# A change to a kernel

A Trainium2 kernel in raw Bass. Each change is traced through the code before it is run; then its result is given, and at the end why.

## The inputs

From the reference program:

~~~python
D_MODEL = 1024
BATCH = 1
SEQ = 1024
DEPTH = 1
MIX_WIDTH = D_MODEL
RWKV_WIDTH = MIX_WIDTH // 2
RWKV_HEAD_DIM = 64
RWKV_HEADS = RWKV_WIDTH // RWKV_HEAD_DIM
RWKV_DECAY_LORA = 64
RWKV_AAA_LORA = 64
RWKV_GATE_LORA = 128
RWKV_GN_EPS = 64e-5
GLA_WIDTH = MIX_WIDTH - RWKV_WIDTH
GLA_HEADS = 4
GLA_DV = GLA_WIDTH // GLA_HEADS
GLA_DK = GLA_DV // 2
GLA_KEY_WIDTH = GLA_HEADS * GLA_DK
GLA_GATE_LORA = 16
GLA_GATE_TEMP = 16.0
GLA_CHUNK = 64
CONV_WIDTH = 3
PLE_DIM = 256
D_FF = -(-8 * D_MODEL // (3 * 256)) * 256
NORM_EPS = 1e-6
RWKV_SPLITS = (RWKV_WIDTH, 2 * RWKV_WIDTH, 3 * RWKV_WIDTH,
               3 * RWKV_WIDTH + 2 * RWKV_DECAY_LORA,
               3 * RWKV_WIDTH + 2 * RWKV_DECAY_LORA + RWKV_AAA_LORA)
RWKV_IN_WIDTH = RWKV_SPLITS[-1] + RWKV_GATE_LORA
GLA_SPLITS = (2 * GLA_KEY_WIDTH + GLA_WIDTH, 2 * GLA_KEY_WIDTH + 2 * GLA_WIDTH)
GLA_IN_WIDTH = GLA_SPLITS[-1] + 2 * GLA_GATE_LORA
IN_WIDTH = RWKV_IN_WIDTH + GLA_IN_WIDTH
GRID_W = 64
def setup_inputs(seed=0):
    out = dict(first_inputs(seed))
    for name, value in second_inputs(seed + 1).items():
        if name != "x":
            out[name + "_2"] = value
    return out
def setup_inputs(seed=0):
    import zlib
    import numpy as np
    out = dict(_drawn_inputs(seed))
    spreads = {}
    factors = {'rwkv_ln_b': 5.857,
     'gla_a_up': 3.0,
     'ple_gate_b': 8.0,
     'ctx_2': 6.264,
     'c_ctx_2': 3.003,
     'b_ada_2': 3.407,
     'norm1_g_2': 8.0,
     'norm2_g_2': 22.074,
     'dw_bias_2': 36.919,
     'conv_ln_g_2': 51.803,
     'conv_ln_b_2': 47.371,
     'rpb_2': 25.1,
     'final_g_2': 21.769}
    for name, (base, spread) in spreads.items():
        noise = np.random.default_rng([zlib.crc32(name.encode()), seed]).standard_normal(out[name].shape)
        drawn = base * np.exp(spread * noise) if base else spread * noise
        out[name] = __import__('jax').numpy.asarray(drawn.astype(out[name].dtype))
    for name, factor in factors.items():
        out[name] = (out[name] * factor).astype(out[name].dtype)
    return out
~~~

## The kernel

This version passes the check below. Parts that the changes do not touch are left out, as marked.

~~~python
import math
from contextlib import ExitStack
import numpy as np
import concourse.bass as bass
from concourse import mybir
F32 = mybir.dt.float32
F32R = mybir.dt.float32r
ALU = mybir.AluOpType
ACTF = mybir.ActivationFunctionType
AX = mybir.AxisListType
PART = 128
TOK = 1024
# ... lines 13 to 15 left out
CH = 64
NBLK = TOK // PART
RW = 512
RPAIR = 4
LANES = 2 * RPAIR
LEVELS = 6
GPAIR = 2
GLEV = LEVELS + 1
# ... lines 24 to 28 left out
GRID = 64
# ... lines 30 to 36 left out
def constants():
    c = {}
    f = np.float32
    c["ident"] = np.eye(PART, dtype=f)
# ... lines 41 to 49 left out
    for d in range(2):
        pos = (t % CH) if d == 0 else (CH - 1 - t % CH)
        ps, pq = pos[:, None], pos[None, :]
        for lev in range(1, GLEV):
            w = 2 ** (lev - 1)
            mid = (pq // (2 * w)) * 2 * w + w
            m = np.where(pq >= mid, (ps >= mid) & (ps <= pq), (ps > pq) & (ps < mid))
            g[d, :, lev] = m & same
# ... lines 58 to 61 left out
    tt = np.arange(CH)
    m = np.zeros((CH, 2, 2, CH), f)
    m[:, 0, 0] = tt[:, None] < tt[None, :]
    m[:, 0, 1] = tt[:, None] <= tt[None, :]
    m[:, 1, 0] = tt[:, None] > tt[None, :]
    m[:, 1, 1] = tt[:, None] >= tt[None, :]
    c["gram_mask"] = np.tile(m.reshape(CH, -1), (2, 1))
    lm = np.zeros((CH, LEVELS, 2, CH), f)
    gm = np.zeros((CH, 2, GLEV, CH), f)
    for d in range(2):
        pos = tt if d == 0 else CH - 1 - tt
        gm[:, d, 0] = np.eye(CH)
        for lev in range(LEVELS):
            w = 2 ** lev
            blk = pos // (2 * w)
            late = (pos % (2 * w)) >= w
            lm[:, lev, d] = (blk[:, None] == blk[None, :]) & late[:, None] & ~late[None, :]
            gm[:, d, lev + 1] = (blk[:, None] == blk[None, :]) & ~late[:, None] & late[None, :]
    c["lev_mask"] = np.tile(lm.reshape(CH, -1), (2, 1))
    c["gla_mask"] = np.tile(gm.reshape(CH, -1), (2, 1))
    c["stack_eye"] = np.tile(np.eye(CH, dtype=f), (2, 1))
# ... lines 83 to 134 left out
    def __call__(self, make, after=None, mark=None, chain=None):
# ... lines 136 to 148 left out
    def start(self, queue, out, in_, after=None):
# ... lines 150 to 209 left out
class Kernel:
    def __init__(self, nc, ins, out, only=None, dumps=None):
        self.nc, self.i, self.out = nc, ins, out
        self.p = Prog(nc)
        self.only, self.dumps, self.made = only, dumps or {}, 0
# ... lines 215 to 224 left out
    def sb(self, stack, name, shape, dt=F32):
        self.made = self.made + 1
        return stack.enter_context(self.nc.sbuf_tensor(f"{name}_{self.made}", shape, dt))
# ... lines 228 to 237 left out
    def setup(self, stack):
# ... lines 239 to 256 left out
        nt = -(-c.n // PART)
        self.cols = self.sb(stack, "cols", [PART, nt * PART])
        self.ident = self.sb(stack, "ident", [PART, PART])
        self.ones = self.sb(stack, "ones", [PART, PART])
        self.st = self.sb(stack, "small", [PART, 3, 64])
        self.t_misc.start(p.sp, self.ident[:], i["k_ident"])
        p.dve(lambda e: e.memset(self.ones[:], 1.0))
        with ExitStack() as tmp:
            rows = self.sb(tmp, "rows", [PART, nt, PART])
# ... lines 266 to 269 left out
            for t in range(nt):
                done = p.pe(lambda e: e.transpose(self.ps[:, 0, t * PART:(t + 1) * PART], rows[:, t, :],
                                                  self.ident[:]), after=self.t_misc.here(), mark=True)
            p.dve(lambda e: e.tensor_copy(self.cols[:], self.ps[:, 0, 0:nt * PART]), after=done)
# ... lines 274 to 276 left out
    def gemm(self, weights, kc, groups, nb, rhs, evac, after=None, tokens=TOK, m=PART, split=False, start=None):
# ... lines 278 to 280 left out
        slot = [w[:, 0:kc * nb * m].rearrange("p (c n) -> p c n", c=kc) for w in self.w]
# ... lines 282 to 289 left out
        def compute(g, s):
            loaded = self.t_w[s].here()
            for b in range(nb):
                pair = (s * nb + b) % 2
# ... lines 294 to 301 left out
                free[pair] = evac(g, b, bank, done) if split else evac(g * nb + b, bank, done)
# ... lines 303 to 317 left out
        if turns:
# ... lines 319 to 321 left out
            free[0] = free[1] = [d.counter.here() for k in left.values() for d in flat_list(k)]
# ... lines 323 to 327 left out
    def in_two_parts(self, high, low, x, after=None):
        p = self.p
        rounded = p.act(lambda e: e.activation(high, x, ACTF.Copy), after=after)
        return [rounded, p.dve(lambda e: e.tensor_tensor(low, x, high.bitcast(F32), ALU.subtract), after=rounded)]
    def fused_mlp(self, stack, nblk, ups, down, x, activate, add):
        p = self.p
        nb = len(ups(0))
        wide = nb * D
# ... lines 336 to 363 left out
        def up(s):
            for b in range(nb):
                pair = b if nb == 2 else s
# ... lines 367 to 373 left out
                if b == nb - 1:
# ... lines 375 to 389 left out
        def run(matmuls, n):
            for _ in range(n):
                next(matmuls)
        def step(g, s, more_up=True, more_load=True, more_down=True):
            ups_left, downs = up(s), add_down(1 - s)
            run(ups_left, HEAD_START)
            for n in range(DC):
                run(downs, 6)
                run(ups_left, (nb * DC * 6 - HEAD_START) // DC)
# ... lines 399 to 416 left out
        run(up(0), nb * DC * 6)
        turns = (nblk - 4) // 2
        before = [d for v in now.values() for d in v]
# ... lines 420 to 434 left out
    def token_sums(self, src, sel, col, after, tokens=TOK):
        p = self.p
        nb = tokens // PART
        p.pe.wait(after)
        for t in range(nb):
            done = p.pe(lambda e: e.matmul(self.ps[:, 4, col + 2 * t:col + 2 * t + 2], src[:, t * PART:(t + 1) * PART], sel,
                                           start=True, stop=True), mark=(t == nb - 1))
        return done
    def rsqrt_small(self, n, after, op0, c0, op1=None, c1=None):
# ... lines 444 to 453 left out
    def over_channels(self, cols, tmp, after, bank=6):
        p = self.p
        nb, heads = cols.shape[1], cols.shape[2]
        w = PART // heads
        wide = tmp[:, 0:nb * PART].rearrange("p (b h w) -> p b h w", b=nb, h=heads)
        src = cols.unsqueeze(3).to_broadcast([PART, nb, heads, w])
        m = p.dve(lambda e: e.tensor_copy(wide, src), after=[after, p.pe.counter.here()])
        p.pe.wait(m)
        for t in range(nb):
            done = p.pe(lambda e: e.transpose(self.ps[:, bank + t // 4, (t % 4) * PART:(t % 4 + 1) * PART], tmp[:, t * PART:(t + 1) * PART],
                                              self.ident[:]), mark=(t == nb - 1))
        return done
    def rms_inverse(self, x, nblk, width, inv, tmp, tokens=TOK, eps=1e-6):
        p = self.p
        nb = tokens // PART
# ... lines 469 to 475 left out
        sums = self.token_sums(inv, self.ones[:, 0:2], 0, [sq, added, start], tokens)
        m = self.rsqrt_small(2 * nb, sums, ALU.mult, 1.0 / width, ALU.add, eps)
        y = self.st[:, 1, 0:2 * nb].rearrange("p (b two) -> p b two", two=2)[:, :, 0:1]
        done = self.over_channels(y, tmp[:, 0, :] if nb * PART <= tokens else None, m)
        nh = -(-tokens // HALF)
        tw = min(tokens, HALF)
        done = p.act(lambda e: e.activation(inv.rearrange("p (h t) -> p h t", h=nh), self.ps[:, 6:6 + nh, 0:tw], ACTF.Copy), after=done)
# ... lines 483 to 499 left out
    def load_x(self, xn, stack):
# ... lines 501 to 504 left out
        def turn(t, last):
            got = self.t_in.start(p.sp, row[:], x[t], after=p.pe.counter.here())
            p.pe.wait([got, p.dve.counter.here()])
            for c in range(DC):
                done = p.pe(lambda e: e.transpose(self.ps[:, c // 4, (c % 4) * PART:(c % 4 + 1) * PART],
                                                  row[:, c * PART:(c + 1) * PART], self.ident[:]), mark=(c == DC - 1))
# ... lines 511 to 521 left out
    def gla(self, xn, ycat):
# ... lines 523 to 529 left out
        with ExitStack() as gs:
# ... lines 531 to 546 left out
            def conv_evac(n, bank, done):
                parity[0] ^= 1
                z, o = zp[parity[0]], cv[parity[0]]
                free = p.act(lambda e: e.activation(z[:, 1:TOK + 1].rearrange("p (h t) -> p h t", h=2), bank, ACTF.Copy),
# ... lines 551 to 565 left out
            def alo_evac(n, bank, done):
                return [p.act(lambda e: e.activation(alo[:].rearrange("p (h t) -> p h t", h=2), bank[0:32], ACTF.Copy), after=done)]
            self.gemm(lambda g: w_in[:, 3392:3424], DC, 1, 1, lambda k, h: xn[:, k, h * HALF:(h + 1) * HALF], alo_evac, None, m=32)
            p.act(lambda e: e.activation(qkv[:, 0:2, :], qkv[:, 0:2, :], ACTF.Copy, scale=CH ** -0.5))
# ... lines 570 to 573 left out
            abb = bass_rep(ab[:], NBLK)
# ... lines 575 to 579 left out
            m = p.dve(lambda e: e.tensor_tensor(la[:], la[:], lb[:], ALU.subtract), after=a)
# ... lines 581 to 583 left out
        with ExitStack() as ls:
# ... lines 585 to 590 left out
            Kb = self.sb(ls, "g_Kb", [PART, 4, GLEV + 1, PART])
            VT = self.sb(ls, "g_VT", [PART, 4, PART])
# ... lines 593 to 597 left out
            S = self.sb(ls, "g_S", [PART, 4, PART])
            self.t_misc.start(p.sp, gsum[:].rearrange("p a b c -> p (a b c)"), i["k_gsum"])
            self.t_misc.start(p.sp, mask[:].rearrange("p a b c -> p (a b c)"), i["k_gla_mask"])
            for t in (Qe, Kb, Pb, S):
                p.dve(lambda e: e.memset(t[:], 0.0))
            p.dve(lambda e: e.memset(ycat[:, 4:8, :], 0.0))
# ... lines 604 to 606 left out
            DIRS, HS, L = range(2), [slice(0, 64), slice(64, 128)], [slice(0, 2), slice(2, 4)]
            def turn(t, last):
# ... lines 609 to 612 left out
                made = [None, None]
                for d in DIRS:
                    for pr in range(2):
# ... lines 616 to 618 left out
                        made[d] = act(lambda e: e.activation(E[:, 2 * d + pr, 1:GSLOT, :].rearrange("p a b -> p (a b)"),
# ... lines 620 to 622 left out
                for sub in range(2):
                    where = [(t * PART + sub * CH, sub), (t * -PART + (7 * PART + (1 - sub) * CH), 1 - sub)]
                    qd, kd, ke, vd, tr, sc, tv = ([None, None] for _ in range(7))
                    for d in DIRS:
# ... lines 627 to 629 left out
                        vd[d] = act(lambda e: e.activation(VT[:, L[d]].rearrange("p l (h t) -> p (l h) t", h=2), qkv[:, 4:8, W], ACTF.Copy),
                                    after=end[d], chain=False)
                        for q_ in (dve, pool):
                            q_.wait([end[d], made[d]])
                        for H in HS:
                            ke[d] = pool(lambda e: e.tensor_tensor(Kb[H, L[d], GLEV, H], qkv[H, 2:4, W], eu[H, :, GLEV + 1], ALU.mult), chain=False)
                        for H in HS:
                            qe = pool(lambda e: e.tensor_tensor(Qe[H, L[d], H], qkv[H, 0:2, W], eu[H, :, GLEV], ALU.mult), chain=False)
                        qd[d] = [qe, dve(lambda e: e.tensor_tensor(Qs[:, L[d]], rep_mid(qkv[:, 0:2, W], GLEV), eu[:, :, 0:GLEV], ALU.mult), chain=False)]
                        for H in HS:
                            kd[d] = dve(lambda e: e.tensor_tensor(Kb[H, L[d], 0:GLEV, H], rep_mid(qkv[H, 2:4, W], GLEV), eu[H, :, 0:GLEV], ALU.mult),
                                        chain=False)
                    for d in DIRS:
                        pe.wait([ke[d], vd[d], end[d]])
                        for l in range(2):
                            pe(lambda e: e.transpose(ps[:, 4 * d, l * PART:(l + 1) * PART], Kb[:, 2 * d + l, GLEV, :], self.ident[:]))
                        for l in range(2):
                            tr[d] = pe(lambda e: e.transpose(ps[:, 4 * d, 256 + l * PART:256 + (l + 1) * PART], VT[:, 2 * d + l, :], self.ident[:]),
                                       mark=(l == 1))
                        act(lambda e: e.activation(KeT[:, L[d]].rearrange("p a b -> p (a b)"), ps[:, 4 * d, 0:256], ACTF.Copy), after=tr[d], chain=False)
                        tv[d] = act(lambda e: e.activation(VP[:, L[d]].rearrange("p a b -> p (a b)"), ps[:, 4 * d, 256:512], ACTF.Copy), chain=False)
                    for d in DIRS:
                        pe.wait([qd[d], kd[d]])
                        for l in range(2):
                            for v in range(GLEV):
                                sc[d] = pe(lambda e: e.matmul(ps[:, 4 * d + 1 + l, v * CH:(v + 1) * CH], Kb[:, 2 * d + l, v, :], Qs[:, 2 * d + l, v, :],
                                                              start=True, stop=True), mark=(l == 1 and v == GLEV - 1))
                    pc, pb, oo, ss, sm = ([None, None] for _ in range(5))
                    for d in DIRS:
                        m = dve(lambda e: e.tensor_tensor(SM[:, L[d]].rearrange("p l v t -> p l (v t)"), ps[:, 4 * d + 1:4 * d + 3, 0:GLEV * CH],
                                                          bass_rep(mask[:, d].rearrange("p v t -> p (v t)"), 2), ALU.mult), after=sc[d], chain=False)
                        pc[d] = dve(lambda e: e.tensor_reduce(Pc[:, L[d]], SM[:, L[d]].rearrange("p l v t -> p l t v"), AX.X, ALU.add), after=m,
                                    chain=False)
                        for H in HS:
                            pb[d] = act(lambda e: e.activation(Pb[H, L[d], H], Pc[H, L[d]], ACTF.Copy), after=pc[d], chain=False)
                    for d in DIRS:
# ... lines 666 to 670 left out
                        for l in range(2):
                            at = ps[:, 4 * d + 3, l * PART:(l + 1) * PART]
                            pe(lambda e: e.matmul(at, VP[:, 2 * d + l, :], Pb[:, 2 * d + l, :], start=True, stop=False))
                            oo[d] = pe(lambda e: e.matmul(at, S[:, 2 * d + l, :], Qe[:, 2 * d + l, :], start=False, stop=True), mark=(l == 1))
                        yv = ycat[:, 4:8, bass.ds(where[d][0], CH)]
                        y = dve(lambda e: e.tensor_tensor(yv, yv, ps[:, 4 * d + 3, 0:256].rearrange("p (a t) -> p a t", t=CH), ALU.add), after=oo[d])
                        m = dve(lambda e: e.tensor_tensor(S[:, L[d]], S[:, L[d]], rep_last(E[:, L[d], GLEV, last_tok:last_tok + 1], PART), ALU.mult),
                                chain=False)
                        m = dve(lambda e: e.tensor_tensor(S[:, L[d]], S[:, L[d]], ps[:, 4 * d + 3, 256:512].rearrange("p (a b) -> p a b", a=2), ALU.add),
# ... lines 680 to 683 left out
        self.dump("d_glao", ycat[:, 4:8, :])
        with ExitStack() as ps_:
            inv = self.sb(ps_, "g_inv", [PART, TOK])
            tmp = self.sb(ps_, "g_tmp", [PART, 2, TOK])
            for h in range(4):
                self.rms_inverse(lambda c: ycat[:, 4 + h, :], 1, PART, inv[:], tmp)
                p.dve(lambda e: e.scalar_tensor_tensor(out=ycat[:, 4 + h, :], in0=ycat[:, 4 + h, :], scalar=self.col("gla_norm"),
                                                       in1=inv[:], op0=ALU.mult, op1=ALU.mult))
                p.dve(lambda e: e.tensor_tensor(ycat[:, 4 + h, :], ycat[:, 4 + h, :], gate[:, h, :], ALU.mult))
            p.meet()
        st.close()
    def rwkv(self, xn, ycat):
# ... lines 696 to 702 left out
        with ExitStack() as gs:
# ... lines 704 to 712 left out
            def shifted(par, bank, done, mu, dst, rows=PART):
                z, s = zp[par], sh[par]
                free = p.act(lambda e: e.activation(z[0:rows, 1:TOK + 1].rearrange("p (h t) -> p h t", h=2), bank[0:rows], ACTF.Copy),
                             after=[done, p.dve.counter.here()])
                p.dve(lambda e: e.tensor_tensor(s[0:rows], z[0:rows, 0:TOK], z[0:rows, 2:TOK + 2], ALU.add), after=free)
                p.dve(lambda e: e.scalar_tensor_tensor(out=s[0:rows], in0=s[0:rows], scalar=0.5, in1=z[0:rows, 1:TOK + 1],
                                                       op0=ALU.mult, op1=ALU.subtract))
# ... lines 720 to 746 left out
        with ExitStack() as gs:
# ... lines 748 to 757 left out
            t2 = self.sb(gs, "r_t2", [PART, TOK])
# ... lines 759 to 779 left out
            t12, freed = (t1, t2), [None, None]
            for c in range(4):
                kk, k = kb[:, c, :], rkv[:, 4 + c, :]
                p.dve(lambda e: e.tensor_scalar(kk, k, self.col("rwkv_k_k", c), None, ALU.mult))
                sq = p.dve(lambda e: e.tensor_tensor(t12[c % 2][:], kk, kk, ALU.mult), after=freed[c % 2])
                freed[c % 2] = sums = self.token_sums(t12[c % 2], hsel[:], 16 * c, sq)
            m = self.rsqrt_small(64, sums, ALU.max, 1e-24)
            for c in range(4):
                kk, bb, k = kb[:, c, :], kb[:, 4 + c, :], rkv[:, 4 + c, :]
                spread = self.over_channels(self.st[:, 1, 16 * c:16 * c + 16].rearrange("p (b h) -> p b h", h=2), t2, m)
# ... lines 790 to 795 left out
                p.dve(lambda e: e.tensor_tensor(kk.rearrange("p (h t) -> p h t", h=2), kk.rearrange("p (h t) -> p h t", h=2),
                                                self.ps[:, 6:8, :], ALU.mult), after=spread)
# ... lines 798 to 802 left out
        self.rwkv_scan(rkv, kb, ycat, sg_dram)
        self.dump("d_ry", ycat[:, 0:4, :])
        with ExitStack() as gs:
# ... lines 806 to 811 left out
            t2 = self.sb(gs, "r_u2", [PART, TOK])
# ... lines 813 to 815 left out
            self.t_misc.start(p.sp, gup[:], i["rwkv_g_up"][0])
            self.t_misc.start(p.sp, sglo[:], lo_dram[2])
            p.meet(self.t_misc.here())
            two = lambda x: x.rearrange("p (h t) -> p h t", h=2)
            def head_sum(src, base, after):
                for h in range(2):
                    done = p.pe(lambda e: e.matmul(self.ps[:, base + h, :], hones[:], src[:, h * HALF:(h + 1) * HALF], start=True, stop=True),
                                after=after, mark=(h == 1))
                return done
            t12, freed = (t1, t3), [None, None]
            for c in range(4):
                y = ycat[:, c, :]
                done = head_sum(y, 2 * (c % 2), p.dve.counter.here())
                p.dve(lambda e: e.scalar_tensor_tensor(out=two(y), in0=self.ps[:, 2 * (c % 2):2 * (c % 2) + 2, :], scalar=-1.0 / 64, in1=two(y),
                                                       op0=ALU.mult, op1=ALU.add), after=done)
                sq = p.dve(lambda e: e.tensor_tensor(t12[c % 2][:], y, y, ALU.mult), after=freed[c % 2])
                freed[c % 2] = sums = self.token_sums(t12[c % 2], hsel[:], 16 * c, sq)
            m = self.rsqrt_small(64, sums, ALU.mult, 1.0 / 64, ALU.add, 64e-5)
            for c in range(4):
                y, r, k, v = ycat[:, c, :], rkv[:, c, :], rkv[:, 4 + c, :], rkv[:, 8 + c, :]
                spread = self.over_channels(self.st[:, 1, 16 * c:16 * c + 16].rearrange("p (b h) -> p b h", h=2), t3, m)
                p.dve(lambda e: e.tensor_tensor(two(y), two(y), self.ps[:, 6:8, :], ALU.mult), after=spread)
                p.dve(lambda e: e.tensor_scalar(y, y, self.col("rwkv_ln_w", c), self.col("rwkv_ln_b", c), ALU.mult, ALU.add))
                m_ = p.dve(lambda e: e.scalar_tensor_tensor(out=t1[:], in0=r, scalar=self.col("rwkv_r_k", c), in1=k, op0=ALU.mult, op1=ALU.mult))
                done = head_sum(t1, 2, m_)
                p.dve(lambda e: e.tensor_tensor(two(t2[:]), self.ps[:, 2:4, :], two(v), ALU.mult), after=done)
                p.dve(lambda e: e.tensor_tensor(y, y, t2[:], ALU.add))
                for h in range(2):
                    done = p.pe(lambda e: e.matmul(self.ps[:, 0 + h, :], gup[:, c * PART:(c + 1) * PART], sglo[:, h * HALF:(h + 1) * HALF],
                                                   start=True, stop=True), after=p.dve.counter.here(), mark=(h == 1))
                p.dve(lambda e: e.tensor_tensor(two(y), two(y), self.ps[:, 0:2, :], ALU.mult), after=done)
            p.meet()
        st.close()
    def rwkv_scan(self, rkv, kb, ycat, sg_dram):
        p, i, ps = self.p, self.i, self.ps
        pe, act, dve = p.pe, p.act, p.dve
        DIRS = range(2)
        with ExitStack() as ls:
            tri = self.sb(ls, "tri", [PART, 2, 2 * PART])
            gmask = self.sb(ls, "gram_mask", [PART, 2, 2, CH])
            lmask = self.sb(ls, "lev_mask", [PART, LEVELS, 2, CH])
            eye = self.sb(ls, "eye", [PART, CH])
            sig = self.sb(ls, "sig", [PART, 2, RW])
# ... lines 859 to 873 stand in the diff
            HS = [slice(0, 64), slice(64, 128)]
            L = [slice(0, 4), slice(4, 8)]
            lanes = [range(0, 4), range(4, 8)]
            half_bank = lambda d, b: ps[:, 4 * d + b, 0:256].rearrange("p (l t) -> p l t", t=CH)
            full_bank = lambda d, b: ps[:, 4 * d + b, :].rearrange("p (l t) -> p l t", t=PART)
            def each(d, b, width, lhsT, rhs, after, start=True, stop=True):
                pe.wait(after)
                for l in lanes[d]:
                    at = (l - 4 * d) * width
                    done = pe(lambda e: e.matmul(ps[:, 4 * d + b, at:at + width], lhsT(l), rhs(l), start=start, stop=stop),
                              mark=(l == lanes[d][-1]))
                return done
            def sums(d, b, terms, after):
                pe.wait(after)
                for l in lanes[d]:
                    at = (l - 4 * d) * CH
                    for n, (lhsT, rhs) in enumerate(terms):
                        done = pe(lambda e: e.matmul(ps[:, 4 * d + b, at:at + CH], lhsT(l), rhs(l), start=(n == 0), stop=(n == len(terms) - 1)),
                                  mark=(l == lanes[d][-1] and n == len(terms) - 1))
                return done
            def turned(d, b, src, after):
                pe.wait(after)
                for l in lanes[d]:
                    at = (l - 4 * d) * PART
                    done = pe(lambda e: e.transpose(ps[:, 4 * d + b, at:at + PART], src[:, l, :], self.ident[:]), mark=(l == lanes[d][-1]))
                return done
            def spread(dst, d, src, after):
                for H in HS:
                    done = act(lambda e: e.activation(dst[H, L[d], H], src(H), ACTF.Copy), after=after, chain=False)
                return done
            def turn(t, last):
                before = p.all_done()
                self.t_in.start(p.sp, sig[:, 0, :], sg_dram[0, t], after=before)
                got = self.t_in.start(p.sp, sig[:, 1, :], sg_dram[1, 7 - t])
                made = [None, None]
                pe.wait([got, before])
                for d in DIRS:
                    for l in lanes[d]:
                        x = l - 4 * d
                        done = pe(lambda e: e.matmul(ps[:, 4 * d + x // 2, (x % 2) * 256:(x % 2) * 256 + 256],
                                                     sig[:, d, x * PART:(x + 1) * PART], tri[:, d, :], start=True, stop=True), mark=(x == 3))
                    cum = ps[:, 4 * d:4 * d + 2, :].rearrange("p b (l x t) -> p (b l) x t", l=2, x=2)
                    act(lambda e: e.activation(Ex[:, L[d]], cum[:, :, 1, :], ACTF.Exp), after=[done, before], chain=False)
                    act(lambda e: e.activation(En[:, L[d]], cum[:, :, 0, :], ACTF.Exp, scale=-1.0), chain=False)
                    made[d] = act(lambda e: e.activation(Ei[:, L[d]], cum[:, :, 0, :], ACTF.Exp), chain=False)
                end = [before, before]
                for sub in range(2):
                    where = [(t * PART + sub * CH, sub), (t * -PART + (7 * PART + (1 - sub) * CH), 1 - sub)]
                    ab, kr, vb, sc, sb = ([None, None] for _ in range(5))
                    for d in DIRS:
                        tok, u = where[d]
                        tc, W = slice(u * CH, (u + 1) * CH), bass.ds(tok, CH)
                        last_tok = u * CH + (CH - 1 if d == 0 else 0)
                        vb[d] = spread(Vb, d, lambda H: rkv[H, 8:12, W], end[d])
                        dve.wait([end[d], made[d]])
                        dve(lambda e: e.tensor_tensor(AR[:, L[d], 0], kb[:, 0:4, W], Ex[:, L[d], tc], ALU.mult), chain=False)
                        for H in HS:
                            dve(lambda e: e.tensor_tensor(Bb[H, L[d], H], kb[H, 4:8, W], En[H, L[d], tc], ALU.mult), chain=False)
                        ab[d] = dve(lambda e: e.tensor_tensor(AR[:, L[d], 1], rkv[:, 0:4, W], Ei[:, L[d], tc], ALU.mult), chain=False)
                        for H in HS:
                            kr[d] = dve(lambda e: e.tensor_tensor(Kb[H, L[d], H], rkv[H, 4:8, W], En[H, L[d], tc], ALU.mult), chain=False)
                        f = dve(lambda e: e.tensor_tensor(fac[:, L[d]], fac[:, L[d]], Ei[:, L[d], last_tok:last_tok + 1], ALU.mult), chain=False)
                        sc[d] = dve(lambda e: e.tensor_tensor(S[:, L[d]], S[:, L[d]], rep_last(fac[:, L[d]], CH), ALU.mult), after=f, chain=False)
                        dve(lambda e: e.tensor_copy(fac[:, L[d]], Ei[:, L[d], last_tok:last_tok + 1]), after=sc[d], chain=False)
                    gb, gk, tv, tb, tk = ([None, None] for _ in range(5))
                    for d in DIRS:
                        gb[d] = each(d, 0, PART, lambda l: Bb[:, l, :], lambda l: AR[:, l].rearrange("p a b -> p (a b)"), [ab[d], end[d]])
                        gk[d] = each(d, 1, PART, lambda l: Kb[:, l, :], lambda l: AR[:, l].rearrange("p a b -> p (a b)"), kr[d])
                        tv[d] = turned(d, 2, Vb, vb[d])
                        tb[d] = turned(d, 3, Bb, None)
                    nb, mk, mr, vt, vc, bt, kt, af = ([None, None] for _ in range(8))
                    for d in DIRS:
                        for H in HS:
                            nb[d] = dve(lambda e: e.tensor_tensor(Nb[H, L[d], H], full_bank(d, 0)[H, :, 0:CH], bass_rep(gmask[H, d, 0], 4), ALU.mult),
                                        after=gb[d], chain=False)
                        af[d] = spread(Ab, d, lambda H: AR[H, L[d], 0], ab[d])
                    for d in DIRS:
                        for H in HS:
                            mk[d] = dve(lambda e: e.tensor_tensor(Mk[H, L[d], H], full_bank(d, 1)[H, :, 0:CH], bass_rep(gmask[H, d, 0], 4), ALU.mult),
                                        after=gk[d], chain=False)
                        act(lambda e: e.activation(VT[:, L[d]], full_bank(d, 2), ACTF.Copy), after=tv[d], chain=False)
                        for H in HS:
# ... lines 956 to 962 stand in the diff
                                    chain=False)
                        bt[d] = act(lambda e: e.activation(BT[:, L[d]], full_bank(d, 3), ACTF.Copy), after=tb[d], chain=False)
                    rh, rn = [None, None], [None, None]
                    for d in DIRS:
                        rh[d] = sums(d, 3, ((lambda l: Ab[:, l, :], lambda l: S[:, l, :]), (lambda l: Mk[:, l, :], lambda l: Vc[:, l, :])),
                                     [af[d], sc[d], mk[d], bt[d]])
# ... lines 969 to 1010 stand in the diff
                    for d in DIRS:
                        yv = ycat[:, 0:4, bass.ds(where[d][0], CH)]
                        e1 = dve(lambda e: e.tensor_tensor(yv, yv, half_bank(d, 1), ALU.add), after=yy[d])
                        end[d] = [e1, yy[d]]
            p.loop(NBLK, turn)
            p.meet()
    def block1_tail(self, A, B, A_room):
        p, i = self.p, self.i
        two = lambda x: x.rearrange("p (h t) -> p h t", h=2)
        wide = lambda w, at=0: (lambda g: w[:, bass.ds(g * 256 + at, 256)])
        rhs = lambda x: (lambda k, h: x[:, k, h * HALF:(h + 1) * HALF])
        def keep(dst):
            return lambda n, bank, done: [p.act(lambda e: e.activation(two(dst[:, n, :]), bank, ACTF.Copy), after=done)]
        with ExitStack() as s:
            self.weight_slots(s)
            self.gemm(wide(i["w_out"][0]), DC, 4, 2, rhs(B), keep(A))
            p.meet()
            self.t_h.start(p.sp, B[:], self.h_dram)
            self.add_normed(A, "norm_mix_post", B, s)
            self.dump("d_h1", B[:])
        A_room.close()
        with ExitStack() as s:
            kept = self.t_h.start(p.sp, self.h_dram, B[:], after=p.dve.counter.here())
            xh, xl = (self.sb(s, n, [PART, DC, TOK], F32R) for n in ("hn_h", "hn_l"))
            with ExitStack() as s2:
                inv = self.sb(s2, "f_inv", [PART, TOK])
                tmp = self.sb(s2, "f_tmp", [PART, 2, TOK])
                self.rms_inverse(lambda c: B[:, c, :], DC, D, inv[:], tmp)
                parted = [None, None]
                for c in range(DC):
                    t = tmp[:, c % 2, :]
                    m = p.dve(lambda e: e.scalar_tensor_tensor(out=t, in0=B[:, c, :], scalar=self.col("norm_ffn_pre", c), in1=inv[:],
                                                               op0=ALU.mult, op1=ALU.mult), after=parted[c % 2])
                    parted[c % 2] = self.in_two_parts(xh[:, c, :], xl[:, c, :], t, m)
                p.meet(kept)
            gate, up, down = i["ffn_gate"][0], i["ffn_up"][0], i["ffn_down"][0]
            act_g, act_h = (self.sb(s, n, [PART, TOK]) for n in ("act_g", "act_h"))
            gated = [None]
            def swiglu(b, bank, done, reader):
                if b == 0:
                    gated[0] = p.act(lambda e: e.activation(two(act_g[:]), bank, ACTF.Silu), after=[done, *reader])
                    return None, None, gated[0]
                m = p.dve(lambda e: e.tensor_tensor(two(act_h[:]), two(act_g[:]), bank, ALU.mult), after=[done, gated[0]])
# ... lines 1054 to 1062 left out
        with ExitStack() as s:
# ... lines 1064 to 1072 left out
            for c in range(2):
                for t in range(NBLK):
                    done = p.pe(lambda e: e.transpose(self.ps[:, 4 + 2 * c + t // 4, (t % 4) * PART:(t % 4 + 1) * PART],
                                                      prow[:, t, c * PART:(c + 1) * PART], self.ident[:]), after=[got, p.dve.counter.here()],
                                mark=(t == NBLK - 1))
                p.act(lambda e: e.activation(two(pT[:, c, :]), self.ps[:, 4 + 2 * c:6 + 2 * c, :], ACTF.Copy), after=done)
# ... lines 1079 to 1122 left out
    def block2_mixers(self, hxA, Y):
# ... lines 1124 to 1134 left out
        def values_from(x, blocks_, dst, free):
# ... lines 1136 to 1141 left out
            for n in range(blocks_):
# ... lines 1143 to 1147 left out
                read[n % 2] = p.act(lambda e: e.activation(dst(n), ps[:, n % 2, :], ACTF.Copy), after=done)
        with ExitStack() as s:
# ... lines 1150 to 1155 left out
            for c in range(DC):
                for n in range(2):
                    done = p.pe(lambda e: e.transpose(ps[:, c // 2, (c % 2) * 256 + n * PART:(c % 2) * 256 + (n + 1) * PART],
                                                      crow[:, n, c * PART:(c + 1) * PART], self.ident[:]), after=got,
                                mark=(c == DC - 1 and n == 1))
            p.act(lambda e: e.activation(hc[:].rearrange("p (b c) t -> p b (c t)", b=4), ps[:, 0:4, :], ACTF.Copy), after=done)
# ... lines 1162 to 1164 left out
            self.gemm(lambda g: w_in[:, bass.ds(g * 256 + 512, 256)], DC, 2, 2, lambda k, h: hc[:, k, :],
                      lambda n, bank, done: [p.act(lambda e: e.activation(kc[:, n, :], bank[:, 0, 0:CTX], ACTF.Copy), after=done)],
# ... lines 1167 to 1172 left out
        with ExitStack() as s:
# ... lines 1174 to 1201 left out
            def qk(n, bank, done):
                dst = q[:, n, :] if self.which == 0 else kr[:, n, :]
                return [p.act(lambda e: e.activation(two(dst), bank, ACTF.Copy), after=done)]
# ... lines 1205 to 1247 left out
    def attention(self, q, qr, kr, VV, kc, vc, Y):
# ... lines 1249 to 1252 left out
        with ExitStack() as s:
            bias = self.sb(s, "a_bias", [PART, 4, RPB_R, GRID])
            cmask = self.sb(s, "a_cmask", [PART, GRID])
            eye = self.sb(s, "a_eye", [PART, CH])
# ... lines 1257 to 1269 left out
            self.t_misc.start(p.sp, eye[:], i["k_stack_eye"])
            a = self.t_misc.start(p.sp, rp[:, 48:48 + RPB_C], i["rpb_2"].rearrange("a h r c -> (a h r) c"))
            a = self.t_misc.start(p.sp, pad_dram.rearrange("h r q c -> (h r) q c"), bass_rep(rp[:], GRID), after=a)
            p.sp.wait(a)
            for h in range(HEADS):
                src = bass.AP(tensor=pad_dram.tensor, offset=h * RPB_R * GRID * PART + GRID - 1,
                              ap=[[PART - 1, GRID], [GRID * PART, RPB_R], [1, GRID]])
                H = (h % 2) * 64
                self.t_misc.start(p.sp, bias[H:H + 64, h // 2, :, :], src)
            p.meet(self.t_misc.here())
            for pr in range(4):
                p.dve(lambda e: e.tensor_tensor(bias[:, pr], bias[:, pr], bass_rep(cmask[:], RPB_R), ALU.add))
            p.meet()
            HS = [slice(0, 64), slice(64, 128)]
            def rows(r, windows):
                pe, act, dve = p.pe, p.act, p.dve
                T = [bass.ds(r * GRID + n * GRID, GRID) for n in range(2)]
# ... lines 1287 to 1291 left out
                for n in range(2):
                    for H in HS:
                        qd[n] = dve(lambda e: e.tensor_copy(Qb[H, 4 * n:4 * n + 4, H], qr[H, :, T[n]]), chain=False)
                        qa[n] = act(lambda e: e.activation(Qc[H, 4 * n:4 * n + 4, H], q[H, :, T[n]], ACTF.Copy), chain=False)
                got, read, high, exped, turned, moved, out, spread = ({} for _ in range(8))
# ... lines 1297 to 1302 left out
                def softmax(u):
                    b, x = 2 * (u % 2), u % 2
                    off = windows[u // 4][1]
                    c = act(lambda e: e.activation(sc[x][:, K8:], ps[:, b + 1, 0:CTX], ACTF.Copy, scale=SC), after=[got[u], exped.get(u - 2)], chain=False)
# ... lines 1307 to 1310 left out
                    high[u] = dve(lambda e: e.tensor_reduce(mx[:, u:u + 1], sc[x][:], AX.X, ALU.max, negate=True), after=[w, c], chain=False)
                def exps(u):
                    x = u % 2
                    exped[u] = act(lambda e: e.activation(P_[x][:], sc[x][:], ACTF.Exp, bias=mx[:, u:u + 1], accum_out=sm[:, u:u + 1]),
                                   after=[high[u], turned.get(u - 2)], chain=False)
                def turn_probs(u):
                    x = u % 2
                    pe.wait([exped[u], moved.get(u - 1)])
                    for j in range(6):
                        turned[u] = pe(lambda e: e.transpose(ps[:, 4 + j // 4, (j % 4) * PART:(j % 4 + 1) * PART], P_[x][:, j * PART:(j + 1) * PART],
                                                             self.ident[:]), mark=(j == 5))
                    a = act(lambda e: e.activation(PT[x][:, 0:512], ps[:, 4, :], ACTF.Copy), after=[turned[u], out.get(u - 2)], chain=False)
                    d = dve(lambda e: e.tensor_copy(PT[x][:, 512:], ps[:, 5, 0:256]), after=[turned[u], out.get(u - 2)], chain=False)
                    moved[u] = [a, d]
                def values(u):
                    x, pr = u % 2, u % 4
                    rs = windows[u // 4][0]
                    pe.wait([moved[u], spread.get(0) if u == 4 else None])
                    for j in range(6):
                        v = VV[:, bass.ds(rs + 2 * j, 1), pr * PART:(pr + 1) * PART].rearrange("p a b -> p (a b)") if j < 4 \
                            else vc[:, j - 4, pr * PART:(pr + 1) * PART]
                        out[u] = pe(lambda e: e.matmul(ps[:, 6, pr * PART:(pr + 1) * PART], PT[x][:, j * PART:(j + 1) * PART], v,
                                                       start=(j == 0), stop=(j == 5)), mark=(j == 5))
                def normalise(n):
                    m = dve(lambda e: e.reciprocal(sm[:, 4 * n:4 * n + 4], sm[:, 4 * n:4 * n + 4]), after=exped[4 * n + 3], chain=False)
                    o6 = ps[:, 6, :].rearrange("p (u c) -> p u c", u=4)
                    for H in HS:
                        spread[n] = dve(lambda e: e.tensor_tensor(ob[H, 4 * n:4 * n + 4, H], o6[H, :, H],
                                                                  sm[H, 4 * n:4 * n + 4].unsqueeze(2).to_broadcast([64, 4, 64]), ALU.mult),
                                        after=[m, out[4 * n + 3]], chain=False)
                def fold(n):
                    pe.wait(spread[n])
                    for u in range(4):
                        f = pe(lambda e: e.matmul(ps[:, 7, (4 * n + u) * GRID:(4 * n + u + 1) * GRID], ob[:, 4 * n + u, :], eye[:],
                                                  start=True, stop=True), mark=(u == 3))
                    act(lambda e: e.activation(Y[:, 0:4, T[n]], ps[:, 7, 256 * n:256 * n + 256].rearrange("p (u c) -> p u c", u=4), ACTF.Copy),
# ... lines 1347 to 1351 left out
                for u in range(8):
# ... lines 1353 to 1356 left out
                    if u:
                        values(u - 1)
# ... lines 1359 to 1365 left out
                values(7)
# ... lines 1367 to 1375 left out
    def block2(self):
# ... lines 1377 to 1432 left out
        with ExitStack() as s:
# ... lines 1434 to 1443 left out
            for t in range(NBLK):
                x = t % 2
                for c in range(DC):
                    done = p.pe(lambda e: e.transpose(ps[:, 2 * x + c // 4, (c % 4) * PART:(c % 4 + 1) * PART], h[:, c, t * PART:(t + 1) * PART],
                                                      self.ident[:]), after=copied[x] if c == 0 else None, mark=(c == DC - 1))
                copied[x] = p.act(lambda e: e.activation(two(row[x][:]), ps[:, 2 * x:2 * x + 2, :], ACTF.Copy), after=[done, t_out[x].here()])
# ... lines 1450 to 1464 left out
def bass_rep(ap, n):
    return ap.unsqueeze(1).to_broadcast([ap.shape[0], n] + list(ap.shape[1:]))
# ... lines 1467 to 1488 left out
~~~

## The check

Each version is built for the chip and then run in the instruction-level simulator with its race detector on. The run must end, and the outputs must be finite and agree with the reference within bounds. A version can fail by a data race, a semaphore race, a deadlock, NaN or inf, wrong values, a read of memory that it has not written, or a refusal by the build. The simulator fills memory that was never written with NaN and refuses most reads of bytes that still belong to an earlier tile.

## Change 1, to the kernel above

~~~diff
--- before.py
+++ after.py
@@ -859,15 +859,16 @@
             Ei, En, Ex = (self.sb(ls, f"s_{n}", [PART, LANES, PART]) for n in ("Ei", "En", "Ex"))
             AR = self.sb(ls, "s_AR", [PART, LANES, 2, CH])
             bd = {n: self.sb(ls, f"s_{n}", [PART, LANES, PART])
-                  for n in ("Vb", "Ab", "Bb", "Kb", "Nb", "Mk", "XTb", "Tb", "Sb", "BT", "KT", "VT")}
-            Vb, Ab, Bb, Kb, Nb, Mk, XTb, Tb, Sb, BT, KT, VT = bd.values()
+                  for n in ("Vb", "Ab", "Bb", "Kb", "Nb", "Mk", "XTb", "Xb", "Sb", "BT", "KT", "VT")}
+            Vb, Ab, Bb, Kb, Nb, Mk, XTb, Xb, Sb, BT, KT, VT = bd.values()
+            Ub, NTb, TT = Xb, Kb, sig[:, 0, :].rearrange("p (l t) -> p l t", l=LANES)
             cm = {n: self.sb(ls, f"s_{n}", [PART, LANES, CH]) for n in ("Vc", "Mrb", "Mrk", "X", "XT", "T", "Rn", "S")}
             Vc, Mrb, Mrk, X, XT, T, Rn, S = cm.values()
             fac = self.sb(ls, "s_fac", [PART, LANES, 1])
             for t, n in ((tri[:].rearrange("p a b -> p (a b)"), "k_tri"), (gmask[:].rearrange("p a b c -> p (a b c)"), "k_gram_mask"),
                          (lmask[:].rearrange("p a b c -> p (a b c)"), "k_lev_mask"), (eye[:], "k_stack_eye")):
                 self.t_misc.start(p.sp, t, i[n])
-            for t in (Vb[:], Ab[:], Bb[:], Kb[:], Nb[:], Mk[:], XTb[:], Tb[:], S[:], Sb[:], ycat[:, 0:4, :]):
+            for t in (Vb[:], Ab[:], Bb[:], Kb[:], Nb[:], Mk[:], XTb[:], Xb[:], S[:], Sb[:], ycat[:, 0:4, :]):
                 dve(lambda e: e.memset(t, 0.0), chain=False)
             dve(lambda e: e.memset(fac[:], 1.0), chain=False)
             p.meet(self.t_misc.here())
@@ -956,7 +957,12 @@
                             vc[d] = act(lambda e: e.activation(Vc[H, L[d]], full_bank(d, 2)[H, :, H], ACTF.Copy), chain=False)
                         tk[d] = turned(d, 2, Kb, vc[d])
                         sb[d] = spread(Sb, d, lambda H: S[H, L[d]], sc[d])
-                    for d in DIRS:
+                    x, xt, xb, xtb, nt = ([None, None] for _ in range(5))
+                    for d in DIRS:
+                        tt = dve(lambda e: e.tensor_tensor(TT[:, L[d]], full_bank(d, 0)[:, :, 0:CH], bass_rep(lmask[:, 0, 1 - d], 4), ALU.mult),
+                                 after=[gb[d], made[0], made[1]], chain=False)
+                        xt[d] = dve(lambda e: e.tensor_tensor(XT[:, L[d]], bass_rep(eye[:], 4), TT[:, L[d]], ALU.subtract), after=tt, chain=False)
+                        xtb[d] = spread(XTb, d, lambda H: XT[H, L[d]], xt[d])
                         dve(lambda e: e.tensor_tensor(Mrb[:, L[d]], full_bank(d, 0)[:, :, CH:], bass_rep(gmask[:, d, 1], 4), ALU.mult),
                             after=gb[d], chain=False)
                         mr[d] = dve(lambda e: e.tensor_tensor(Mrk[:, L[d]], full_bank(d, 1)[:, :, CH:], bass_rep(gmask[:, d, 1], 4), ALU.mult),
@@ -969,42 +975,50 @@
                         kt[d] = act(lambda e: e.activation(KT[:, L[d]], full_bank(d, 2), ACTF.Copy), after=tk[d], chain=False)
                     for d in DIRS:
                         rn[d] = dve(lambda e: e.tensor_scalar(Rn[:, L[d]], half_bank(d, 3), -1.0, None, ALU.mult), after=rh[d], chain=False)
-                    x, xt, xb, xy = ([None, None] for _ in range(4))
-                    for lev in range(LEVELS):
-                        first, final = lev == 0, lev == LEVELS - 1
-                        cur_x = (lambda l: eye[:]) if first else (lambda l: X[:, l, :])
-                        cur_xt = (lambda l: eye[:]) if first else (lambda l: XT[:, l, :])
-                        cur_xb = (lambda l: self.ident[:]) if first else (lambda l: XTb[:, l, :])
-                        lx, tm, t2, xx = ([None, None] for _ in range(4))
-                        for d in DIRS:
-                            lx[d] = each(d, 0, CH, lambda l: Nb[:, l, :], cur_x, [nb[d], mr[d], x[d]])
-                        for d in DIRS:
-                            tm[d] = dve(lambda e: e.tensor_tensor(T[:, L[d]], half_bank(d, 0), bass_rep(lmask[:, lev, d], 4), ALU.mult),
-                                        after=[lx[d], xy[d]], chain=False)
-                            t2[d] = spread(Tb, d, lambda H: T[H, L[d]], [tm[d], xy[d]])
-                        if not final:
-                            for d in DIRS:
-                                xx[d] = each(d, 1, CH, cur_xb, lambda l: T[:, l, :], [tm[d], xb[d]])
-                        for d in DIRS:
-                            xy[d] = each(d, 2, CH, lambda l: Tb[:, l, :], cur_xt, [t2[d], kt[d], xt[d]])
+                    for d in DIRS:
+                        lx = each(d, 0, CH, lambda l: Nb[:, l, :], lambda l: eye[:], [nb[d], mr[d]])
+                        tm = dve(lambda e: e.tensor_tensor(T[:, L[d]], half_bank(d, 0), bass_rep(lmask[:, 0, d], 4), ALU.mult), after=lx, chain=False)
+                        x[d] = dve(lambda e: e.tensor_tensor(X[:, L[d]], bass_rep(eye[:], 4), T[:, L[d]], ALU.subtract), after=tm, chain=False)
+                        xb[d] = spread(Xb, d, lambda H: X[H, L[d]], x[d])
+                        tn = turned(d, 1, Nb, mk[d])
+                        nt[d] = act(lambda e: e.activation(NTb[:, L[d]], full_bank(d, 1), ACTF.Copy), after=[tn, tk[d]], chain=False)
+                    for lev in range(1, LEVELS):
+                        final = lev == LEVELS - 1
+                        lx, ly, tm, tt, xx, xy = ([None, None] for _ in range(6))
                         for d in DIRS:
                             if not final:
-                                old = bass_rep(eye[:], 4) if first else X[:, L[d]]
-                                x[d] = dve(lambda e: e.tensor_tensor(X[:, L[d]], old, half_bank(d, 1), ALU.subtract), after=[xx[d], x[d]], chain=False)
-                            old = bass_rep(eye[:], 4) if first else XT[:, L[d]]
-                            xt[d] = dve(lambda e: e.tensor_tensor(XT[:, L[d]], old, half_bank(d, 2), ALU.subtract), after=[xy[d], xt[d]], chain=False)
-                            xb[d] = spread(XTb, d, lambda H: XT[H, L[d]], xt[d])
+                                lx[d] = each(d, 0, CH, lambda l: Nb[:, l, :], lambda l: X[:, l, :], x[d])
+                            ly[d] = each(d, 1, CH, lambda l: NTb[:, l, :], lambda l: XT[:, l, :], [nt[d], xt[d]])
+                        for d in DIRS:
+                            if not final:
+                                tm[d] = dve(lambda e: e.tensor_tensor(T[:, L[d]], half_bank(d, 0), bass_rep(lmask[:, lev, d], 4), ALU.mult),
+                                            after=lx[d], chain=False)
+                            tt[d] = dve(lambda e: e.tensor_tensor(TT[:, L[d]], half_bank(d, 1), bass_rep(lmask[:, lev, 1 - d], 4), ALU.mult),
+                                        after=ly[d], chain=False)
+                        for d in DIRS:
+                            if not final:
+                                xx[d] = each(d, 2, CH, lambda l: XTb[:, l, :], lambda l: T[:, l, :], [tm[d], xtb[d], kt[d]])
+                            xy[d] = each(d, 3, CH, lambda l: Xb[:, l, :], lambda l: TT[:, l, :], [tt[d], xb[d], rn[d]])
+                        for d in DIRS:
+                            if not final:
+                                x[d] = dve(lambda e: e.tensor_tensor(X[:, L[d]], X[:, L[d]], half_bank(d, 2), ALU.subtract), after=[xx[d], x[d], xb[d]],
+                                           chain=False)
+                            xt[d] = dve(lambda e: e.tensor_tensor(XT[:, L[d]], XT[:, L[d]], half_bank(d, 3), ALU.subtract), after=[xy[d], xt[d], xtb[d]],
+                                        chain=False)
+                            xtb[d] = spread(XTb, d, lambda H: XT[H, L[d]], [xt[d], xx[d]])
+                            if not final:
+                                xb[d] = spread(Xb, d, lambda H: X[H, L[d]], [x[d], xy[d]])
                     uu, uc, ub = ([None, None] for _ in range(3))
                     for d in DIRS:
-                        uu[d] = each(d, 0, CH, lambda l: XTb[:, l, :], lambda l: Rn[:, l, :], [rn[d], xb[d]])
+                        uu[d] = each(d, 0, CH, lambda l: XTb[:, l, :], lambda l: Rn[:, l, :], [rn[d], xtb[d]])
                     for d in DIRS:
                         uc[d] = dve(lambda e: e.tensor_copy(T[:, L[d]], half_bank(d, 0)), after=uu[d], chain=False)
-                        ub[d] = spread(Tb, d, lambda H: T[H, L[d]], uc[d])
+                        ub[d] = spread(Ub, d, lambda H: T[H, L[d]], [uc[d], xy[d]])
                     yy, ss = [None, None], [None, None]
                     for d in DIRS:
                         ss[d] = sums(d, 3, ((lambda l: BT[:, l, :], lambda l: T[:, l, :]), (lambda l: KT[:, l, :], lambda l: Vc[:, l, :])),
                                      [uc[d], bt[d], kt[d]])
-                        yy[d] = sums(d, 1, ((lambda l: Sb[:, l, :], lambda l: AR[:, l, 1]), (lambda l: Tb[:, l, :], lambda l: Mrb[:, l, :]),
+                        yy[d] = sums(d, 1, ((lambda l: Sb[:, l, :], lambda l: AR[:, l, 1]), (lambda l: Ub[:, l, :], lambda l: Mrb[:, l, :]),
                                             (lambda l: VT[:, l, :], lambda l: Mrk[:, l, :])), [ub[d], sb[d]])
                     for d in DIRS:
                         s1 = dve(lambda e: e.tensor_tensor(S[:, L[d]], S[:, L[d]], half_bank(d, 3), ALU.add), after=ss[d], chain=False)
~~~

### Trace

1. Hunks in order.
 - Allocation: `Tb` becomes `Xb` at the same size. Aliases are `Ub = Xb`, `NTb = Kb`, and `TT` = `sig[:, 0, :]` seen as 8 lanes of 64. The memset list follows the rename.
 - Before `Mrb`: the DVE makes `TT` and `XT` from bank 4d+0, and ACT spreads `XTb`.
 - After `rn`: the level loop goes. A peeled level 0 makes `T`, `X`, `Xb` through bank 0 and `NTb` through bank 1. Levels 1 to 5 use banks 0 (`lx`), 1 (`ly`), 2 (`xx`) and 3 (`xy`).
 - Tail: `uu` waits on `xtb`, `ub` writes `Ub` after `uc` and `xy`, and `yy` reads `Ub`.

2. Shapes and space. `sig` is [128, 2, 512] F32 and 8*64 = 512, so `TT` fits exactly in half 0. `Xb` is as large as `Tb` was; nothing grows. The inputs of `tt` are one PSUM tensor and one SBUF broadcast. The Trainium skill's PSUM page allows a Vector instruction one PSUM tensor input, and every new `tensor_tensor` has at most one. `nt` is ACT reading one whole bank, 4*128 fp32 = 2 KiB. No GpSimd instruction touches PSUM.

3. Can `TT` overwrite `sig[:, 0, :]` while it is needed? Its readers are the d=0 `tri` matmuls, and `made[0]` is an exp issued behind an exp that waits on their `done`. `tt` waits `[gb[d], made[0], made[1]]`. The `made[1]` term matters because `TT[:, L[1]]`, columns 256 to 511, also lies in the half used by d=0. Sub 1 does not read `sig` as a matmul input again. The next turn's DMA starts `after=before` with `before = p.all_done()`. The body of `all_done` is left out; its printed use already guards DMA into `sig` against the engines.

4. Is level 0's algebra right? `gb` leaves N[s, t] with s on partitions. The old `lx` gives N^T, and `lmask[:, 0, d]` keeps row late, column early. `TT` must be that transposed: row early, column late. For d=1, pos is 63 - t; with t=5, w=1: 5 % 2 = 1 is late, while 58 % 2 = 0 is early. At w=32, t=5 is early and 58 is late. The reversal swaps early and late at every level and keeps the blocks together, so `lmask[..., 1 - d]` is the transpose. The missing `gmask` costs nothing: early and late within one block already imply s<t for d=0 and s>t for d=1. `XT = eye - TT` and `X = eye - T` are therefore transposes.

5. Later levels. The old update was X - X·mask(N^T X). `lx` is Nb^T X = N^T X, and `xx` is XTb^T T = X T: unchanged. `ly` is NTb^T XT = N X^T, and `xy` is Xb^T TT = X^T·mask^T(N X^T). The old one was T^T X^T. With X block diagonal at width w, mask(N^T X) = M X, where M is the masked N^T. Both forms give X^T M^T X^T. At lev=1, X has blocks of 2 and w=2; at lev=5, blocks of 32 and w=32. At lev=5 `X` is not updated; `xy` needs X as left by lev=4, where `final` is false and `xb` was written. The result equals the old one up to rounding.

6. Does `NTb = Kb` lose K or its zeros? Readers of `Kb` are `gk` and `tk`; `nt` waits `[tn, tk[d]]`, and both precede or equal `tn` on PE, where matmuls complete in order by the skill's TensorE page. `nt` overwrites all 128 columns, off-diagonal blocks included. Those hold the transpose of `Nb`, whose off-diagonal blocks were memset to 0 and never written, so they are zeros. The next sub writes only `Kb[H, L[d], H]` and finds zeros around it. That write follows `dve.wait([end[d], made[d]])`; `end[d]` contains `yy[d]`, behind every `ly` on PE, and the first `ly` waited `nt[d]`.

7. Bank 1 at `tn`. `turned(d, 1, Nb, mk[d])` overwrites the whole bank, while `mr[d]` reads its upper columns; the argument names only `mk`. Is `mr` ordered? `lx` just above, for the same d, does `pe.wait([nb[d], mr[d]])`, and PE issues `tn` after that wait. `Nb` is complete by the same wait. The first `ly` then overwrites bank 1 after `nt[d]`, its ACT reader.

8. Bank 0. DVE readers of `gb` are `nb`, `tt`, `Mrb`; `mr` follows all of them on the in-order DVE queue. Does `mr` finishing show that `tt` finished? The skill describes DVE as strict FIFO with a drain between operations, and `xt[d]`, issued between, waits on `tt`. `Mrb` is directly before `mr`, with the same reliance on FIFO. Level 0 `lx` follows `mr`; lev=1 `lx` waits `x[d]`, behind `tm`.

9. Banks 2 and 3. At lev=1 `xx` waits `kt[d]`, the ACT reader of `tk`; `xy` waits `rn[d]`, the reader of `rh`. At lev=3, `xx` waits `tm[d]`, which follows `lx`, which waited lev 2's `x[d]`, the reader of bank 2. `xy` waits `tt[d]`, behind `ly`, behind lev 2's `xt[d]`, the reader of bank 3. After lev=5, `ss` writes bank 3 after `uc`, `uu`, `xtb`, `xt`. `uu` writes bank 0 after the same `xtb`; its last reader was lev 4's `tm`, long before. `yy` writes bank 1 after `ub`, behind lev 5's `tt`.

10. Same-engine reads after writes; the skill warns that the drain does not make these safe.
 - `xt` waits `tt`, and the peeled `x` waits `tm`.
 - Looped `x` waits `[xx, x, xb]`, covering its old value and the ACT reader of `X`; PE's `lx` precedes `xx`.
 - Looped `xt` waits `[xy, xt, xtb]` in the same way, with `ly` before `xy`.
 - `T` is rewritten after a later `lx`, behind the previous `xx`; `TT` after a later `ly`, behind the previous `xy`.

11. Block buffers. `XTb` is rewritten after `[xt[d], xx[d]]`; at lev=5 `xx[d]` is None, and lev 4's `xx` is before lev 5's `xy`, on which `xt` waited. `Xb` is rewritten after `[x[d], xy[d]]`. `Ub` waits `[uc[d], xy[d]]`, so the final `xy` has read `Xb`. Each spread fills diagonal blocks only, and the memset list names `XTb` and `Xb`, so the full 128-wide stationary reads find zeros elsewhere.

12. Sub 1 reuse. Early `TT`, `XT` and `XTb` writes descend from sub 1's `gb[d]`, which waited `end[d]`. All sub 0 `xy`, `ly` and `uu` lie before `yy` on PE, and the last `xtb` spread was waited by `uu`. `T` is rewritten after sub 1's `lx`, behind `ss` and `yy`, with `ub` waited by `yy`. `Xb` follows through `x`.

13. Removed waits and cycles. The old `[t2, kt, xt]` wait carried `kt` for bank 2; it is now on `xx`. The old loop's wait on `mr` is on the peeled `lx`. `rn` is on both `xy` and `uu`. `VT`'s ACT copy precedes `kt` on ACT, which PE awaited. Every wait names something issued earlier in program order, so no cycle forms. The name `x` is an integer in the `tri` loop and a list afterwards, and the integer use does not recur within a turn.

14. Weighing. No fault was met. The riskiest new access is `tn` overwriting bank 1 with only `mk[d]` named; `pe.wait([nb[d], mr[d]])` inside the preceding `lx` closes it. Next is `TT` over `sig`, closed by `made[0], made[1]` and `before`. What remains is the left-out body of the synchronisation helper. The forecast is that the version passes.

Verdict before the run: it passes the check (chance of passing: 90 in 100).

### Result

The version passed the check.

## Why change 1 passed

A near version failed with a data race:

~~~text
RaceCondition: Single-core race (core 0)
WRITE(s_X_85) without proper synchronization with prior op READ(s_X_85) which is Activation instruction #309, but this WRITE is only synchronized with Activation instructions through #308.
Prior Instruction I-3173 : ACT Activation wait:S[pe]>=R[Activation_tmp_3170] out=[dt.float32@s_Xb_77_set:[[1024, 64], [128, 4], [1, 64]]] in=[dt.float32@s_X_85_set:[[512, 64], [1, 256]], 0, 1, 0] func=ActivationFunctionType.Copy  update:S[act]++1
[cut]
~~~

From that version to this one:

~~~diff
--- before.py
+++ after.py
@@ -1002,7 +1002,7 @@
                         for d in DIRS:
                             if not final:
-                                x[d] = dve(lambda e: e.tensor_tensor(X[:, L[d]], X[:, L[d]], half_bank(d, 2), ALU.subtract), after=[xx[d], x[d]],
+                                x[d] = dve(lambda e: e.tensor_tensor(X[:, L[d]], X[:, L[d]], half_bank(d, 2), ALU.subtract), after=[xx[d], x[d], xb[d]],
                                            chain=False)
-                            xt[d] = dve(lambda e: e.tensor_tensor(XT[:, L[d]], XT[:, L[d]], half_bank(d, 3), ALU.subtract), after=[xy[d], xt[d]],
+                            xt[d] = dve(lambda e: e.tensor_tensor(XT[:, L[d]], XT[:, L[d]], half_bank(d, 3), ALU.subtract), after=[xy[d], xt[d], xtb[d]],
                                         chain=False)
                             xtb[d] = spread(XTb, d, lambda H: XT[H, L[d]], [xt[d], xx[d]])
~~~

The weak place is the in-place update of `X` while ACT still copies it into `Xb`. In the level loop, `xb[d] = spread(Xb, d, lambda H: X[H, L[d]], [x[d], xy[d]])` reads `X` on ACT, and the next level's `x[d]` rewrites `X` on DVE. `xx[d]` waits `[tm[d], xtb[d], kt[d]]`, which reaches ACT only as far as `xtb[d]`, issued just before `xb[d]`.

The near version waited `[xx[d], x[d]]`. Its message fits: the write to `s_X_85` is synchronized with ACT through #308, and the unordered reader is #309, an ACT copy from `s_X_85` to `s_Xb_77` that waits on `S[pe]`. Likely #308 ends the `xtb` spread and #309 starts the `xb` spread. The level and `d` are not shown. The peeled spread is an unlikely candidate, since `ly` waits `nt[d]`, a later ACT instruction.

Adding `xb[d]` to the update's `after` orders the reader first. The rule comes from the message and the code: an in-place write must wait for every other engine's reader of the old value. The `xtb[d]` added for `XT` guards the same pattern, though `xy[d]` already waits on `xb[d]`, which ACT issues after `xtb[d]`. Whether it is needed alone was not run.

On a chip. No chip run of this version is shown, and a pass in the simulator leaves that open.

The trace in hindsight. The forecast was right. Step 10 decided it, with "Looped `x` waits `[xx, x, xb]`, covering its old value and the ACT reader of `X`". Step 14 ranked `tn` as riskiest, while the near run broke at `X`.

Step 3 is false where it says "The `made[1]` term matters because `TT[:, L[1]]`" lies in the half used by d=0. The readers of that half are the d=0 matmuls, so `made[0]` covers both lane groups; `made[1]` follows the d=1 matmuls, which read `sig[:, 1, :]`.

Step 3 also rested on the left-out body of `all_done`. The pass settles, for the checker, the doubts over `sig`, bank 1 at `tn`, and `NTb` over `Kb`.

To carry over. When a loop updates a buffer in place and another engine spreads it into a copy, check that the update waits, directly or through another engine, for that spread or for a later compute instruction of the spreading engine, since a matmul that waits on an earlier instruction of the spreading engine does not cover it.
